# A change to a kernel

A Trainium2 kernel in raw Bass. Each change is traced through the code before it is run; then its result is given, and at the end why.

## The inputs

From the reference program:

~~~python
D_MODEL = 1024
BATCH = 1
SEQ = 256
DEPTH = 2
CHUNK = 128
EPS = 1e-6
A_GROUPS = 4
A_GROUP_DIM = 128
A_WIDTH = A_GROUPS * A_GROUP_DIM
B_HEADS = 4
B_KEY_DIM = 64
B_VAL_DIM = 128
B_QK_WIDTH = B_HEADS * B_KEY_DIM
B_V_WIDTH = B_HEADS * B_VAL_DIM
B_GATE_RANK = 16
B_GATE_NORMALIZER = 16.0
EVEN_SPLITS = (A_WIDTH, A_WIDTH, B_QK_WIDTH, B_QK_WIDTH, B_GATE_RANK, B_V_WIDTH, B_V_WIDTH)
EVEN_IN = sum(EVEN_SPLITS)
EVEN_MIX_WIDTH = A_WIDTH + B_V_WIDTH
C_HEADS = 16
C_HEAD_DIM = 64
C_WIDTH = C_HEADS * C_HEAD_DIM
ODD_SPLITS = (C_WIDTH, C_WIDTH, C_WIDTH, C_WIDTH, C_HEADS)
ODD_IN = sum(ODD_SPLITS)
D_FF_DENSE = 2816
N_EXPERTS = 8
TOP_K = 2
D_FF_EXPERT = 3584
N_EVEN = (DEPTH + 1) // 2
N_ODD = DEPTH // 2
GRID_W = 64
CTX_LEN = 256
ROPE_THETA = 10000.0
Q_BLOCK = 128
MLA_HEADS = 4
MLA_Q_RANK = 256
MLA_KV_RANK = 128
MLA_NOPE = 64
MLA_ROPE = 32
MLA_V = 64
DIFF_HEADS = 4
DIFF_QK = 32
DIFF_V = 2 * DIFF_QK
GQA_HEADS = 8
GQA_KV_HEADS = 2
GQA_DIM = 64
def setup_inputs(seed=0):
    out = dict(first_inputs(seed))
    for name, value in second_inputs(seed + 1).items():
        if name != "x":
            out[name + "_2"] = value
    return out
def setup_inputs(seed=0):
    import zlib
    import numpy as np
    out = dict(_drawn_inputs(seed))
    spreads = {}
    factors = {'even_ln_b': 3.379,
     'odd_q_g': 4.427,
     'odd_k_g': 4.613,
     'g_attn_pre_2': 2.837,
     'g_mla_q_2': 8.0,
     'g_mla_kv_2': 6.627,
     'lambda_q2_2': 4.157,
     'lambda_k2_2': 7.056,
     'g_diff_sub_2': 12.034,
     'g_gqa_q_2': 8.0,
     'g_gqa_k_2': 8.0,
     'g_ffn_post_2': 2.896,
     'lambda_q1_2': 4.005,
     'lambda_k1_2': 8.0}
    for name, (base, spread) in spreads.items():
        noise = np.random.default_rng([zlib.crc32(name.encode()), seed]).standard_normal(out[name].shape)
        drawn = base * np.exp(spread * noise) if base else spread * noise
        out[name] = __import__('jax').numpy.asarray(drawn.astype(out[name].dtype))
    for name, factor in factors.items():
        out[name] = (out[name] * factor).astype(out[name].dtype)
    return out
~~~

## The kernel

This version passes the check below. Parts that the changes do not touch are left out, as marked.

~~~python
from contextlib import ExitStack
import numpy as np
import concourse.bass as bass
from concourse import mybir
ALU = mybir.AluOpType
ACT = mybir.ActivationFunctionType
AX = mybir.AxisListType
F32 = mybir.dt.float32
F32R = mybir.dt.float32r
U32 = mybir.dt.uint32
P = 128
D = 1024
KT = D // P
T = 256
CHUNK = 128
EPS = 1e-6
PACK = KT * P
A_W, B_QK, B_V, RANK = 512, 256, 512, 16
CLAMP = 70.0
SUB = 32
C_HEADS = 16
FF = 2816
FF_STEPS = FF // P
N_EXP, FF_EXP = 8, 3584
EXP_STEPS = FF_EXP // P
MOE_STEPS = N_EXP * EXP_STEPS
GRID_W = 64
ROPE_THETA = 10000.0
MLA_QK = 96
MLA_SCALE = 96.0 ** -0.5
DIFF_SCALE = 32.0 ** -0.5
LAMBDA_INIT = [0.8 - 0.6 * float(np.exp(-0.3 * l)) for l in range(2)]
RING = 6
AHEAD = 5
N_EVEN_IN, N_ODD_IN, N_IN, N_IN_KV, N_ADA = 21, 33, 16, 8, 48
SECTIONS = [("ada0", N_ADA), ("ada1", N_ADA), ("even_in", N_EVEN_IN), ("even_o", 8), ("even_ffn", 3 * FF_STEPS),
            ("odd_in", N_ODD_IN), ("odd_o", 8), ("router", 1), ("moe", 3 * MOE_STEPS)]
for _l in range(2):
    SECTIONS += [(f"in{_l}", N_IN), (f"kvb{_l}", 1), (f"qb{_l}", 1), (f"out{_l}", 8), (f"ffn{_l}", 3 * FF_STEPS)]
START, _n = {}, 0
for _name, _count in SECTIONS:
    START[_name] = _n
    _n += _count
N_PACKS = _n
COUNT = dict(SECTIONS)
def stream_order():
    def all_of(*names):
        return [(START[n], COUNT[n]) for n in names]
    order = all_of("ada0", "ada1", "even_in", "even_o", "even_ffn", "odd_in", "odd_o", "router", "moe")
    for _ in ("context", "latents"):
        order += all_of("in0", "kvb0", "qb0", "out0", "ffn0")
    order += [(START["in1"], N_IN_KV), (START["kvb1"], 1)]
    order += all_of("in1", "kvb1", "qb1", "out1", "ffn1")
    merged = []
    for s, n in order:
        if merged and sum(merged[-1]) == s:
            merged[-1] = (merged[-1][0], merged[-1][1] + n)
        else:
            merged.append((s, n))
    return merged
TOTAL = sum(n for _, n in stream_order())
VEC = {}
_n = 0
for _name, _count in ([("zero", 1), ("one", 1), ("eps", 1), ("eps64", 1),
                       ("g_even_mix", 8), ("g_even_ffn", 8), ("g_odd_mix", 8), ("g_odd_ffn", 8), ("g_final", 8),
                       ("head_g", 4), ("gate_bias", 2), ("odd_q_g", 1), ("odd_k_g", 1), ("forget_bias", 1),
                       ("cond", 16)]
                      + [(f"{n}{l}", c) for l in range(2) for n, c in
                         (("g_attn_pre", 8), ("g_attn_post", 8), ("g_ffn_pre", 8), ("g_ffn_post", 8), ("b_ada", 48),
# ... lines 70 to 73 left out
N_VEC = _n
MAT = {}
# ... lines 76 to 82 left out
N_MAT = _n
class Seen:
    def __init__(self):
        self.count = {}
    def next(self, sem, n=1):
        self.count[sem.name] = self.count.get(sem.name, 0) + n
        return self.count[sem.name]
    def now(self, sem):
        return self.count.get(sem.name, 0)
def build(nc, w_packs, vecs, mats, x_t, ctx_t, w_s_t, b_s_row, ln_g_row, ln_b_row, gate_up, out_t):
    with ExitStack() as stack:
        def sb(name, shape, dt=F32):
            return stack.enter_context(nc.sbuf_tensor(name, shape, dt))
        made = {}
        def ev(name):
            if name not in made:
                made[name] = stack.enter_context(nc.semaphore(name))
            return made[name]
        raw = sb("raw", [P, RING, PACK])
        w_hi = sb("w_hi", [P, RING, PACK], F32R)
        w_lo = sb("w_lo", [P, RING, PACK], F32R)
        lat = sb("lat", [P, KT, T])
        con = sb("con", [P, KT, T])
        h_hi = sb("h_hi", [P, KT, T], F32R)
        h_lo = sb("h_lo", [P, KT, T], F32R)
        tmp = sb("tmp", [P, KT, T])
        sq = sb("sq", [P, KT, T])
        vec = sb("vec", [P, N_VEC])
        mat = sb("mat", [P, N_MAT])
        rs = sb("rs", [P, T])
        prob = sb("prob", [P, 2, 512])
        prob_t = sb("prob_t", [P, 2, 4 * T])
        logit = sb("logit", [P, 2, T])
        sg = sb("sg", [P, 2, T])
        prod = sb("prod", [P, 2, T])
        f_hi = sb("f_hi", [P, 2, T], F32R)
        f_lo = sb("f_lo", [P, 2, T], F32R)
        mod = sb("mod", [P, 2, N_ADA, 2])
        gains = sb("gains", [P, 2, 4, KT, 2])
        small = sb("small", [P, 64])
        cond_s = sb("cond_s", [P, KT, 2])
        cond_hi = sb("cond_hi", [P, KT, 2], F32R)
        cond_lo = sb("cond_lo", [P, KT, 2], F32R)
        neg_lam = sb("neg_lam", [P, 2])
        g_sub = sb("g_sub", [P, 2])
        arena = sb("arena", [P, 11264])
        def V(name, j=None):
            a, n = VEC[name]
            return vec[:, a:a + n] if j is None else vec[:, a + j:a + j + 1]
        def M(name):
            a, n = MAT[name]
            return mat[:, a:a + n]
        at = [0]
        def part(*shape, start=None):
            if start is not None:
                at[0] = start
            n = int(np.prod(shape))
            a = arena[:, at[0]:at[0] + n]
            at[0] += n
            assert at[0] <= 11264
            if len(shape) == 2:
                a = a.rearrange("p (a b) -> p a b", b=shape[1])
            if len(shape) == 3:
                a = a.rearrange("p (a b c) -> p a b c", b=shape[1], c=shape[2])
            return a
        U = part(4, T, start=0)
        VA = part(2, A_W)
        VN = part(2, A_W)
        QT = part(2, T)
        KTT = part(2, T)
        VB = part(2, B_V)
        OG = part(4, T)
        G = part(2, T)
        GX = part(2, T)
        EK = part(2, 8, P)
        QQ = part(2, T)
        QI = part(2, P)
        KD = part(2, P)
        WS = part(4, P)
        BS = part(4, P)
        LNG, LNB = prob_t[:, 0, 0:A_W], prob_t[:, 0, A_W:2 * A_W]
        ATS = prob_t[:, 1, :].rearrange("p (a b c) -> p a b c", a=2, b=4)
        KDT = prob[:, 0, 0:2 * P].rearrange("p (a b) -> p a b", a=2)
        ST = prob[:, 0, 2 * P:4 * P].rearrange("p (a b) -> p a b", a=2)
        GUP = prob[0:RANK, 1, 0:B_QK]
        GLR = logit[:, 0, :]
        OQ = part(8, T, start=0)
        OK = part(8, T)
        OV = part(2, D)
        OO = part(8, T)
        OC = part(T)
        ONC = part(T)
        OF = part(T)
        GB = part(8, T, start=0)
        RL = part(2, P, start=2048)
        GATE = part(2, N_EXP)
        GATE2 = part(2, N_EXP)
        GT = part(T)
        KM = part(4, 2 * T, start=0)
        KD2 = part(2, 2 * T)
        KG = part(2 * T)
        VM = part(4, 256)
        VD = part(4, 256)
        VG = part(4, 128)
        QM = part(4, T)
        QD = part(2, T)
        QG = part(4, T)
        ZR = part(8, T)
        KPE = part(T)
        psum = [stack.enter_context(nc.psum_tensor(f"bank{b}", [P, 512], F32)) for b in range(8)]
        def half(b, j):
            return psum[b][:, j * T:(j + 1) * T]
        raw_in = [ev(f"raw_in{j}") for j in range(RING)]
        hi_done, lo_done, pack_used = ev("hi_done"), ev("lo_done"), ev("pack_used")
        block = stack.enter_context(nc.Block())
        def odd_heads():
            return [dict(h=h, row=64 * (h % 2), k=64, q=lambda c, h=h: OQ[64 * (h % 2):64 * (h % 2) + 64, h // 2, c * P:(c + 1) * P],
                         keys=lambda n, h=h: OK[64 * (h % 2):64 * (h % 2) + 64, h // 2, 0:n],
                         v=lambda s, h=h: OV[:, s, h * 64:(h + 1) * 64],
                         out=(6 + (h // 2) % 2, 64 * (h % 2), 0), last=h % 2 == 1, tile=h // 2) for h in range(C_HEADS)]
# ... lines 203 to 227 left out
        def heads_and_keys(kind):
            if kind == "odd":
                return odd_heads(), lambda c: c + 1
            if kind == "context":
                return block2_heads(T, 2), lambda c: 2
            return block2_heads(0, 4), lambda c: 4
        ROPED = [("rot_mla", "cos_mla", "sin_mla", MLA_QK, QM[0:MLA_QK, 0:2, :]),
# ... lines 235 to 242 left out
        def _(sp):
# ... lines 244 to 246 left out
            def load(first, c, it, slot, wait):
                if wait:
                    sp.wait_ge(lo_done, c)
                sp.dma_start(raw[:, slot, :], w_packs[it]).then_inc(raw_in[slot], 16)
            for first, count in stream_order():
                done = 0
                while done < count:
# ... lines 254 to 264 left out
                    if n == RING:
                        sp.dma_start(mat[:], mats).then_inc(ev("mat_in"), 16)
                        sp.dma_start(lat[:].rearrange("p k t -> p (k t)"), x_t).then_inc(ev("lat_in"), 16)
                        sp.dma_start(con[:].rearrange("p k t -> p (k t)"), ctx_t).then_inc(ev("con_in"), 16)
# ... lines 269 to 278 left out
        def _(pe):
            seen = Seen()
            pos = [0]
            lin = [0]
            def mm3(out, a_hi, a_lo, first, last, w_slot, cols, swap=False, check=False):
                hi, lo = w_hi[:, w_slot, cols], w_lo[:, w_slot, cols]
                for n, (x, y) in enumerate(((hi, a_hi), (hi, a_lo), (lo, a_hi))):
                    if swap:
                        x, y = y, x
                    ins = pe.matmul(out, x, y, start=first and n == 0, stop=last and n == 2, skip_group_check=check)
                return ins
            def linear(kt=KT, tokens=False, rhs=(h_hi, h_lo)):
                s = pos[0] % RING
                pe.wait_ge(lo_done, pos[0] + 1)
                if lin[0] >= 2:
                    pe.wait_ge(ev("lin_read"), lin[0] - 1)
# ... lines 295 to 301 left out
                else:
                    for k in range(kt):
                        ins = mm3(half(b, 0), rhs[0][:, k, :], rhs[1][:, k, :], k == 0, k == kt - 1, s,
                                  slice(k * P, (k + 1) * P))
                ins.then_inc(pack_used, 1)
                pos[0] += 1
                lin[0] += 1
            def lin_all_read():
                pe.wait_ge(ev("lin_read"), lin[0])
            def norm_sum(tiles=KT):
                for k in range(tiles):
                    if k % 2 == 0:
                        pe.wait_ge(ev("squares"), seen.next(ev("squares")))
                    ins = pe.matmul(half(6, 0), M("ones"), sq[:, k, :], start=k == 0, stop=k == tiles - 1)
                ins.then_inc(ev("sum_ready"), 1)
            def ffn(steps):
                base = pos[0]
                up_base = seen.now(ev("act_ready"))
                def up(s, par, p):
                    if not isinstance(s, int) or up_base + s >= 2:
                        pe.wait_ge(ev("act_ready"), up_base + s - 1)
                    for w in range(2):
                        pe.wait_ge(lo_done, p + w + 1)
                        slot = (base + (3 * par[1] - 1 if par[1] else 0) + w) % RING
                        for k in range(KT):
                            ins = mm3(half(4 + par[0], w), h_hi[:, k, :], h_lo[:, k, :], k == 0, k == KT - 1,
                                      slot, slice(k * P, (k + 1) * P))
                        ins.then_inc(pack_used, 1)
                def down(s, par, p, first=False, last=False):
                    pe.wait_ge(lo_done, p + 1)
                    pe.wait_ge(ev("act_ready"), up_base + s + 1)
                    slot = (base + par[1]) % RING
                    for m in range(KT):
                        ins = mm3(half(m // 2, m % 2), f_hi[:, par[0], :], f_lo[:, par[0], :],
                                  first and m % 2 == 0, last, slot, slice(m * P, (m + 1) * P), check=True)
                    ins.then_inc(pack_used, 1)
                up(0, (0, 0), base)
                up(1, (1, 1), base + 2)
# ... lines 340 to 348 left out
            def attention(kind):
# ... lines 350 to 368 left out
                def turn(u):
                    i, c = units[u]
                    pe.wait_ge(ev("prob_ready"), seen.now(ev("prob_ready")) + u + 1)
                    if u >= 2:
                        pe.wait_ge(ev("prob_t_ready"), seen.now(ev("prob_t_ready")) + u - 1)
                    for s in range(n_keys(c)):
                        ins = pe.transpose(psum[2 + u % 2][:, s * P:(s + 1) * P], prob[:, u % 2, s * P:(s + 1) * P], M("ident"))
                    ins.then_inc(ev("turned"), 1)
# ... lines 377 to 385 left out
                    for s in range(ns):
                        c0 = 0 if n_keys(0) > s else 1
                        ins = pe.matmul(psum[bank][row:row + 64, w * T + c0 * P:(w + 1) * T], hd["v"](s), pt[:, s, c0 * P:T],
                                        start=s == 0, stop=s == ns - 1)
                    ins.then_inc(ev("value_done"), 1)
                scores(0)
                for u in range(len(units)):
                    if u + 1 < len(units):
                        scores(u + 1)
                    turn(u)
                    if u % 2 == 0 and u >= 2:
                        values(u // 2 - 1)
                values(len(heads) - 1)
                seen.next(ev("exp_done"), len(units))
                seen.next(ev("prob_ready"), len(units))
                seen.next(ev("prob_t_ready"), len(units))
                seen.next(ev("pair_read"), sum(h["last"] for h in heads))
            pe.wait_ge(ev("cond_ready"), seen.next(ev("cond_ready")))
            def ada(j, p, col):
                pe.wait_ge(lo_done, p + 1)
                for k in range(KT):
                    ins = mm3(psum[7][:, col], cond_hi[:, k, :], cond_lo[:, k, :], k == 0, k == KT - 1, j,
                              slice(k * P, (k + 1) * P))
                ins.then_inc(pack_used, 1)
            with pe.Fori(0, 2 * N_ADA // RING) as i:
                for j in range(RING):
                    ada(j, i * RING + j, bass.ds(i * (2 * RING) + 2 * j, 2))
            pos[0] = 2 * N_ADA
            pe.wait_ge(ev("mat_in"), 16)
            pe.wait_ge(ev("lam_prod"), seen.next(ev("lam_prod")))
            pe.matmul(psum[6][:, 0:4], M("ones")[0:32, :], small[0:32, 0:4], start=True, stop=True).then_inc(ev("lam_sum"), 1)
            norm_sum()
            pe.wait_ge(ev("h_ready"), seen.next(ev("h_ready"), KT))
            for n in range(N_EVEN_IN):
                linear(tokens=5 <= n < 13)
            lin_all_read()
            pe.wait_ge(ev("gup_in"), 16)
            for t in range(2):
                ins = pe.matmul(half(6, t), GUP[:, t * P:(t + 1) * P], GLR[0:RANK, :], start=True, stop=True)
            ins.then_inc(ev("gate_done"), 1)
            pe.wait_ge(ev("vn_ready"), 1)
            pe.wait_ge(ev("ws_ready"), 1)
            for g in range(4):
                for c in range(2):
                    ins = pe.matmul(psum[2 + g // 2][:, (g % 2) * T + c * P:(g % 2) * T + (c + 1) * P],
                                    VN[:, c, g * P:(g + 1) * P], WS[:, g, :], start=True, stop=True)
            ins.then_inc(ev("spatial_done"), 1)
            pe.wait_ge(ev("decays_ready"), 1)
            for t in range(2):
                ins = pe.transpose(psum[7][:, t * P:(t + 1) * P], KD[:, t, :], M("ident"))
            ins.then_inc(ev("kd_turned"), 1)
            for par in range(2):
# ... lines 438 to 500 left out
            for l in range(2):
                for stream in ("context", "latents"):
# ... lines 503 to 517 left out
                    lin_all_read()
                    pe.wait_ge(lo_done, pos[0] + 1)
                    s = pos[0] % RING
                    for h in range(4):
# ... lines 522 to 524 left out
                    for tk in range(2):
# ... lines 526 to 528 left out
                        ins = pe.matmul(half(6, tk), h_hi[:, 0, tt], vl, start=False, stop=True)
                    ins.then_inc(pack_used, 1)
                    pos[0] += 1
                    if not only_kv:
                        pe.wait_ge(lo_done, pos[0] + 1)
                        s = pos[0] % RING
                        for h in range(4):
                            for k in range(2):
                                ins = mm3(half(2 + h // 2, h % 2), h_hi[:, 1 + k, :], h_lo[:, 1 + k, :], k == 0, k == 1, s,
                                          slice((2 * h + k) * P, (2 * h + k + 1) * P))
                        ins.then_inc(pack_used, 1)
                        pos[0] += 1
                    if stream == "latents":
# ... lines 542 to 565 left out
        def _(act):
# ... lines 567 to 570 left out
            def A(out, in_, func, **kw):
                return act.activation(out, in_, func, **kw)
            def step(ins):
                steps[0] += 1
                ins.then_inc(ev("act_step"), 1)
            def settle():
                act.wait_ge(ev("act_step"), steps[0])
            def wait(name, n=1):
                act.wait_ge(ev(name), seen.next(ev(name), n))
            def split_at(p, slot, turn, reuse):
                act.wait_ge(raw_in[slot], 16 * turn + 16)
                if reuse:
                    act.wait_ge(pack_used, p - RING + 1)
                    act.wait_ge(lo_done, p - RING + 1)
                A(w_hi[:, slot, :], raw[:, slot, :], ACT.Copy).then_inc(hi_done, 1)
            def split_to(p):
                while nsplit[0] < min(p, TOTAL):
                    n = nsplit[0]
                    split_at(n, n % RING, n // RING, n >= RING)
                    nsplit[0] += 1
            def lin_wait():
                split_to(2 * N_ADA + nlin_pos[0] + AHEAD)
                nlin_pos[0] += 1
                act.wait_ge(pack_used, 2 * N_ADA + nlin_pos[0])
                b = 4 + nlin[0] % 2
                nlin[0] += 1
                return b
            nlin_pos = [0]
            nffn = [0]
            def fm(out, func=ACT.Copy, **kw):
                b = lin_wait()
                A(out, half(b, 0), func, **kw).then_inc(ev("lin_read"), 1)
            def tm(out, func=ACT.Copy, **kw):
                b = lin_wait()
                A(out, half(b, 0).rearrange("p (a b) -> p a b", a=2), func, **kw).then_inc(ev("lin_read"), 1)
            def rsqrt_of(out, in_, scale, bias, sem):
                step(A(out, in_, ACT.Ln, scale=scale, bias=bias))
                settle()
                A(out, out, ACT.Exp, scale=-0.5).then_inc(sem, 1)
            def norm(x, shift=None):
                for k in range(0, KT, 2):
                    A(sq[:, k:k + 2, :], x[:, k:k + 2, :], ACT.Square).then_inc(ev("squares"), 1)
                wait("sum_ready")
                rsqrt_of(rs[:], half(6, 0), 1.0 / D, V("eps"), ev("rs_ready"))
                if shift is not None:
                    for k in range(KT):
                        wait("scaled")
                        A(h_hi[:, k, :], tmp[:, k, :], ACT.Identity, bias=shift(k)).then_inc(ev("h_hi_ready"), 1)
            def split_tmp():
                for k in range(KT):
                    wait("scaled")
                    A(h_hi[:, k, :], tmp[:, k, :], ACT.Copy).then_inc(ev("h_hi_ready"), 1)
            def skip_linears(n):
                for _ in range(n):
                    split_to(2 * N_ADA + nlin_pos[0] + AHEAD)
                    nlin_pos[0] += 1
                    nlin[0] += 1
            def ffn(n_steps):
# ... lines 629 to 632 left out
                def one(s, par, off, it):
                    act.wait_ge(pack_used, first + 2 if isinstance(s, int) and s == 0 else s * 3 + (first + 1))
                    if not isinstance(s, int) or base + s >= 2:
                        act.wait_ge(ev("act_ready"), base + s - 1)
                    A(sg[:, par, :], half(4 + par, 0), ACT.Silu).then_inc(ev("silu_done"), 1)
                    for j in range(3):
                        p = p0 + off + j
                        if isinstance(s, int) and p >= TOTAL:
                            continue
                        slot = p % RING
                        split_at(it * RING + p if it is not None else p, slot,
                                 (it + p // RING) if it is not None else p // RING, True)
# ... lines 645 to 656 left out
            def attention(kind):
                heads, n_keys = heads_and_keys(kind)
                for u in range(2 * len(heads) + 1):
                    if u < 2 * len(heads):
                        n = n_keys(u % 2) * P
                        wait("max_ready")
                        src = logit[:, u % 2, 0:n] if kind == "odd" else psum[u % 2][:, 0:n]
                        A(prob[:, u % 2, 0:n], src, ACT.Exp, bias=small[:, 8 + u % 2:9 + u % 2],
                          accum_out=small[:, 10 + u % 2:11 + u % 2]).then_inc(ev("exp_done"), 1)
                    if u >= 1:
                        v = u - 1
                        c, i = v % 2, v // 2
                        ns = n_keys(c)
                        wait("turned")
                        if i >= 2:
                            act.wait_ge(ev("value_done"), seen.now(ev("value_done")) + i - 1)
                        out = prob_t[:, i % 2, :].rearrange("p (s t) -> p s t", t=T)[:, 0:ns, c * P:(c + 1) * P]
                        A(out, psum[2 + v % 2][:, 0:ns * P].rearrange("p (s t) -> p s t", t=P), ACT.Copy)\
                            .then_inc(ev("prob_t_ready"), 1)
                seen.next(ev("value_done"), len(heads))
            act.wait_ge(ev("vec_in"), 16)
            A(cond_s[:].rearrange("p k s -> p (k s)"), V("cond"), ACT.Silu).then_inc(ev("cond_silu"), 1)
            split_to(RING)
            with act.Fori(0, (2 * N_ADA - RING) // RING) as i:
                for j in range(RING):
                    split_at(i * RING + (RING + j), j, i + 1, True)
            nsplit[0] = 2 * N_ADA
            split_to(2 * N_ADA + AHEAD)
            wait("lam_sum")
            A(small[:, 4:8], psum[6][:, 0:4], ACT.Exp).then_inc(ev("lam_exp"), 1)
            act.wait_ge(ev("lat_in"), 16)
            norm(lat, lambda k: V("zero"))
            fm(GLR)
            for t in range(2):
                fm(QT[:, t, :], scale=0.125)
            for t in range(2):
                fm(KTT[:, t, :])
            for t in range(4):
                tm(VB[:, :, t * P:(t + 1) * P])
            for t in range(4):
                tm(VA[:, :, t * P:(t + 1) * P], ACT.Gelu_apprx_tanh)
            for t in range(4):
                fm(U[:, t, :], ACT.Gelu_apprx_tanh)
            for t in range(4):
                fm(OG[:, t, :], ACT.Silu)
            wait("gate_done")
# ... lines 703 to 745 left out
            for t in range(8):
                fm(OO[:, t, :], ACT.Sigmoid)
            act.wait_ge(ev("lin_read"), nlin[0])
            A(OF[0:C_HEADS], OF[0:C_HEADS], ACT.Identity, bias=V("forget_bias")[0:C_HEADS]).then_inc(ev("f_ready"), 1)
            wait("abs_ready")
# ... lines 751 to 774 left out
            for l in range(2):
                for s, (stream, x) in enumerate((("context", con), ("latents", lat))):
# ... lines 777 to 779 left out
                    if (l, s) == (0, 0):
                        act.wait_ge(ev("con_in"), 16)
                        wait("x_ready")
                    norm(x, lambda k: mod[:, l, k, col:col + 1])
# ... lines 784 to 791 left out
                    if not only_kv:
# ... lines 793 to 796 left out
                        for t in range(4):
                            fm(ZR[:, 2 + t, :])
                    act.wait_ge(ev("lin_read"), nlin[0])
                    n = 2 if only_kv else 8
                    A(sq[:, 0:n, :], ZR[:, 0:n, :], ACT.Square).then_inc(ev("squares"), 1)
# ... lines 802 to 813 left out
                    n = 1 if only_kv else 3
                    A(h_hi[:, 0:n, :], tmp[:, 0:n, :], ACT.Copy).then_inc(ev("latents_hi"), 1)
                    split_to(2 * N_ADA + nlin_pos[0] + AHEAD)
                    nlin_pos[0] += 1
                    act.wait_ge(pack_used, 2 * N_ADA + nlin_pos[0])
                    for b in range(2):
                        A(KM[0:64, 2 * b:2 * b + 2, k0:k0 + T], psum[b][0:64, :].rearrange("p (a t) -> p a t", a=2), ACT.Copy)\
# ... lines 821 to 823 left out
                    if not only_kv:
                        split_to(2 * N_ADA + nlin_pos[0] + AHEAD)
                        nlin_pos[0] += 1
                        act.wait_ge(pack_used, 2 * N_ADA + nlin_pos[0])
                        for b in range(2):
                            A(QM[0:MLA_QK, 2 * b:2 * b + 2, :], psum[2 + b][0:MLA_QK, :].rearrange("p (a t) -> p a t", a=2),
                              ACT.Copy, scale=MLA_SCALE).then_inc(ev("qm_ready"), 1)
                    if only_kv:
                        wait("context_keys_ready")
# ... lines 833 to 841 left out
                    for m in range(KT):
                        fm(ZR[:, m, :])
                    act.wait_ge(ev("lin_read"), nlin[0])
                    norm(ZR)
                    wait("x_ready")
                    norm(x, lambda k: mod[:, l, 24 + k, col:col + 1])
                    ffn(FF_STEPS)
                    act.wait_ge(pack_used, 2 * N_ADA + nlin_pos[0])
                    for b in range(4):
                        step(A(ZR[:, 2 * b:2 * b + 2, :], psum[b][:, :].rearrange("p (a t) -> p a t", a=2), ACT.Copy))
# ... lines 852 to 855 left out
        def _(v):
# ... lines 857 to 861 left out
            def step(ins):
                steps[0] += 1
                ins.then_inc(ev("dve_step"), 1)
            def settle():
                v.wait_ge(ev("dve_step"), steps[0])
            def link(ins):
                step(ins)
                settle()
            def wait(name, n=1):
                v.wait_ge(ev(name), seen.next(ev(name), n))
            def split_at(p, slot, reuse):
                v.wait_ge(hi_done, p + 1)
                if reuse:
                    v.wait_ge(pack_used, p - RING + 1)
                v.tensor_tensor(w_lo[:, slot, :], raw[:, slot, :], w_hi[:, slot, :].bitcast(F32), ALU.subtract)\
                    .then_inc(lo_done, 1)
            def split_to(p):
                while nsplit[0] < min(p, TOTAL):
                    n = nsplit[0]
                    split_at(n, n % RING, n >= RING)
                    nsplit[0] += 1
            def norm(x, gain, shift=None, out=None):
# ... lines 884 to 894 left out
                for k in range(KT):
                    wait("h_hi_ready")
                    v.scalar_tensor_tensor(h_lo[:, k, :], tmp[:, k, :], shift(k), h_hi[:, k, :].bitcast(F32), ALU.add,
                                           ALU.subtract).then_inc(ev("h_ready"), 1)
            def low_part(k):
                wait("h_hi_ready")
                v.tensor_tensor(h_lo[:, k, :], tmp[:, k, :], h_hi[:, k, :].bitcast(F32), ALU.subtract)\
                    .then_inc(ev("h_ready"), 1)
            def others_read(n):
                for _ in range(n):
                    split_to(2 * N_ADA + npos[0] + AHEAD)
                    npos[0] += 1
                    nlin[0] += 1
            def add_linears(x):
                for m in range(KT):
                    split_to(2 * N_ADA + npos[0] + AHEAD)
                    npos[0] += 1
                    v.wait_ge(pack_used, 2 * N_ADA + npos[0])
                    b = 4 + nlin[0] % 2
                    nlin[0] += 1
                    v.tensor_tensor(x[:, m, :], x[:, m, :], half(b, 0), ALU.add).then_inc(ev("lin_read"), 1)
                v.wait_ge(ev("lin_read"), nlin[0])
                v.sem_inc(ev("x_ready"), 1)
            def ffn(n_steps, gated=False):
# ... lines 919 to 922 left out
                def one(s, par, off, it, e=None):
                    v.wait_ge(ev("silu_done"), base + s + 1)
                    if not isinstance(s, int) or base + s >= 2:
                        v.wait_ge(pack_used, s * 3 + (start - 1))
                    v.tensor_tensor(prod[:, par, :], sg[:, par, :], half(4 + par, 1), ALU.mult).then_inc(ev("prod_done"), 1)
                    v.wait_ge(ev("prod_done"), base + s + 1)
                    if e is not None:
                        v.tensor_tensor(prod[:, par, :], prod[:, par, :], GB[:, e, :], ALU.mult).then_inc(ev("gated"), 1)
                        v.wait_ge(ev("gated"), base - FF_STEPS + s + 1)
                    v.tensor_copy(f_hi[:, par, :], prod[:, par, :]).then_inc(ev("f_hi_done"), 1)
                    v.wait_ge(ev("f_hi_done"), base + s + 1)
                    v.tensor_tensor(f_lo[:, par, :], prod[:, par, :], f_hi[:, par, :].bitcast(F32), ALU.subtract)\
# ... lines 935 to 959 left out
            def log_sigmoid(x, t, out, n):
                v.scalar_tensor_tensor(t, x, -1.0, x, ALU.mult, ALU.min).then_inc(ev("abs_ready"), 1)
                wait("softplus_ready")
                link(v.scalar_tensor_tensor(out, x, 0.0, t, ALU.min, ALU.subtract))
            def attention(kind, pair_done):
# ... lines 965 to 967 left out
                def merged(i):
                    v.wait_ge(ev("value_done"), seen.now(ev("value_done")) + i + 1)
                    pair_done(heads[i])
                for u in range(total + 3):
                    if u < total:
# ... lines 973 to 976 left out
                        if kind == "odd":
# ... lines 978 to 980 left out
                            if c:
                                step(v.tensor_copy(logit[:, 1, 0:P], psum[u % 2][:, 0:P]))
                            link(v.tensor_tensor(logit[:, c, d:d + P], psum[u % 2][:, d:d + P], M("mask_add"), ALU.add))
                            src = logit[:, c, 0:n]
                        elif u >= 2:
                            v.wait_ge(ev("exp_done"), seen.now(ev("exp_done")) + u - 1)
                        v.tensor_reduce(small[:, 8 + u % 2:9 + u % 2], src, AX.X, ALU.max, negate=True).then_inc(ev("max_ready"), 1)
                    if 1 <= u <= total:
                        w = u - 1
                        n = n_keys(w % 2) * P
                        v.wait_ge(ev("exp_done"), seen.now(ev("exp_done")) + w + 1)
                        link(v.reciprocal(small[:, 12 + w % 2:13 + w % 2], small[:, 10 + w % 2:11 + w % 2]))
                        v.tensor_scalar(prob[:, w % 2, 0:n], prob[:, w % 2, 0:n], small[:, 12 + w % 2:13 + w % 2], None, ALU.mult)\
                            .then_inc(ev("prob_ready"), 1)
                    if u >= 4 and u % 2 == 0 and heads[u // 2 - 2]["last"]:
                        merged(u // 2 - 2)
                seen.next(ev("exp_done"), total)
                seen.next(ev("value_done"), len(heads))
            wait("cond_silu")
            link(v.tensor_copy(cond_hi[:], cond_s[:]))
            v.tensor_tensor(cond_lo[:], cond_s[:], cond_hi[:].bitcast(F32), ALU.subtract).then_inc(ev("cond_ready"), 1)
            v.wait_ge(ev("vec_in"), 16)
            for l in range(2):
                lam = V(f"lambdas{l}")
                ins = v.tensor_tensor(small[0:32, 2 * l:2 * l + 2], lam[0:32, 0:2], lam[0:32, 2:4], ALU.mult)
                if l == 1:
                    ins.then_inc(ev("lam_prod"), 1)
            split_to(RING)
            with v.Fori(0, (2 * N_ADA - RING) // RING) as i:
                for j in range(RING):
                    split_at(i * RING + (RING + j), j, True)
            nsplit[0] = 2 * N_ADA
            split_to(2 * N_ADA + AHEAD)
            wait("lam_exp")
            for l in range(2):
                link(v.tensor_tensor(neg_lam[:, l:l + 1], small[:, 4 + 2 * l + 1:6 + 2 * l], small[:, 4 + 2 * l:5 + 2 * l], ALU.subtract))
                link(v.tensor_scalar(neg_lam[:, l:l + 1], neg_lam[:, l:l + 1], -LAMBDA_INIT[l], None, ALU.add))
                link(v.tensor_scalar(g_sub[:, l:l + 1], V(f"g_sub{l}"), 1.0 - LAMBDA_INIT[l], None, ALU.mult))
                v.wait_ge(pack_used, 2 * N_ADA)
                src = psum[7][:, l * 96:(l + 1) * 96].rearrange("p (m s) -> p m s", s=2)
                link(v.tensor_tensor(mod[:, l, :, :], src, V(f"b_ada{l}").unsqueeze(2).to_broadcast([P, N_ADA, 2]), ALU.add))
                def g(name):
                    return V(name).unsqueeze(2).to_broadcast([P, KT, 2])
                link(v.scalar_tensor_tensor(gains[:, l, 0], mod[:, l, 8:16, :], 1.0, g(f"g_attn_pre{l}"), ALU.add, ALU.mult))
                link(v.tensor_tensor(gains[:, l, 1], mod[:, l, 16:24, :], g(f"g_attn_post{l}"), ALU.mult))
                link(v.scalar_tensor_tensor(gains[:, l, 2], mod[:, l, 32:40, :], 1.0, g(f"g_ffn_pre{l}"), ALU.add, ALU.mult))
                link(v.tensor_tensor(gains[:, l, 3], mod[:, l, 40:48, :], g(f"g_ffn_post{l}"), ALU.mult))
            v.wait_ge(ev("mat_in"), 16)
            v.wait_ge(ev("ws_in"), 16)
            v.tensor_tensor(WS, WS, M("mask01").unsqueeze(1).to_broadcast([P, 4, P]), ALU.mult).then_inc(ev("ws_ready"), 1)
            norm(lat, lambda k: V("g_even_mix", k), lambda k: V("zero"))
            others_read(N_EVEN_IN)
            v.wait_ge(ev("lin_read"), nlin[0])
            for c in range(2):
                link(v.bn_stats(small[:, 32 + 6 * c:38 + 6 * c], VA[:, c, :]))
                link(v.bn_aggr(small[:, 48 + 2 * c:50 + 2 * c], small[:, 32 + 6 * c:38 + 6 * c]))
            v.tensor_copy(small[:, 16:18], small[:, 49:52:2]).then_inc(ev("var_ready"), 1)
# ... lines 1038 to 1069 left out
            link(v.tensor_tensor(VN, VN, LNG.unsqueeze(1).to_broadcast([P, 2, A_W]), ALU.mult))
            v.tensor_tensor(VN, VN, LNB.unsqueeze(1).to_broadcast([P, 2, A_W]), ALU.add).then_inc(ev("vn_ready"), 1)
            wait("exps_ready", 4)
            for t in range(2):
# ... lines 1074 to 1112 left out
            def add_down():
                v.wait_ge(pack_used, 2 * N_ADA + npos[0])
                for b in range(4):
                    step(v.tensor_tensor(lat[:, 2 * b:2 * b + 2, :], lat[:, 2 * b:2 * b + 2, :],
                                         psum[b][:, :].rearrange("p (a t) -> p a t", a=2), ALU.add))
                settle()
                v.sem_inc(ev("x_ready"), 1)
# ... lines 1120 to 1131 left out
            def odd_pair(hd):
                t = hd["tile"]
                v.tensor_tensor(tmp[:, t, :], half(hd["out"][0], 0), OO[:, t, :], ALU.mult).then_inc(ev("pair_read"), 1)
            attention("odd", odd_pair)
            v.wait_ge(ev("pair_read"), seen.next(ev("pair_read"), 8))
            def hand_on():
                for k in range(KT):
                    v.sem_inc(ev("scaled"), 1)
                for k in range(KT):
                    low_part(k)
# ... lines 1142 to 1150 left out
            top = small[:, 32:48].rearrange("p (t n) -> p t n", t=2)
            v.tensor_tensor(small[:, 24:26].unsqueeze(2), top[:, :, 1:2], top[:, :, 0:1], ALU.subtract).then_inc(ev("top_diff"), 1)
            wait("top_exp")
            link(v.tensor_scalar(small[:, 26:28], small[:, 24:26], 1.0, None, ALU.add))
# ... lines 1155 to 1173 left out
            for l in range(2):
                for s, (stream, x) in enumerate((("context", con), ("latents", lat))):
# ... lines 1176 to 1219 left out
                    def pair(hd):
                        t, b = hd["tile"], hd["out"][0]
                        if hd["kind"] == "diff":
                            link(v.tensor_scalar(sq[:, 4 + t, :], half(b, 1), neg_lam[:, l:l + 1], None, ALU.mult))
                            v.tensor_tensor(tmp[:, t, :], half(b, 0), sq[:, 4 + t, :], ALU.add).then_inc(ev("pair_read"), 1)
                        else:
                            v.tensor_copy(tmp[:, t, :], half(b, 0)).then_inc(ev("pair_read"), 1)
# ... lines 1227 to 1230 left out
                    link(v.scalar_tensor_tensor(tmp[:, 2:4, :], tmp[:, 2:4, :], g_sub[:, l:l + 1], sq[:, 2:4, :], ALU.mult, ALU.mult))
                    hand_on()
                    others_read(KT)
                    def post(which):
                        norm(ZR, lambda k: gains[:, l, which, k, col:col + 1])
                        link(v.tensor_tensor(x[:], x[:], tmp[:], ALU.add))
                        v.sem_inc(ev("x_ready"), 1)
                    post(1)
                    norm(x, lambda k: gains[:, l, 2, k, col:col + 1], lambda k: mod[:, l, 24 + k, col:col + 1])
                    ffn(FF_STEPS)
                    post(3)
            v.sem_inc(ev("out_ready"), 1)
def _column_packs(w):
    k, n = w.shape
    pad = -n % P
    if pad:
        w = np.concatenate([w, np.zeros((k, pad), w.dtype)], axis=1)
    return w.reshape(KT, P, -1, P).transpose(2, 1, 0, 3).reshape(-1, P, PACK)
def _fill_ffn(out, w1, w3, w2):
    up = [[a.reshape(-1, KT, P, a.shape[-1] // P, P) for a in (w1, w3)]][0]
    n_exp, per = up[0].shape[0], up[0].shape[3]
    n = n_exp * per
    dest = out.reshape(-1, P, KT, P)
    for w in range(2):
        for e in range(n_exp):
            src = up[w][e].transpose(2, 1, 0, 3)
            for f in range(per):
                s = e * per + f
                at = w if s == 0 else 3 * s - 1 + w
                dest[at] = src[f]
    rows = w2.reshape(-1, P, D)
    for s in range(n):
        out[3 * s + 4 if s < n - 1 else 3 * n - 1] = rows[s]
def _weight_packs(a):
    packs = np.zeros((N_PACKS, P, PACK), np.float32)
    def put(name, values):
        packs[START[name]:START[name] + values.shape[0]] = values
    for l in range(2):
        put(f"ada{l}", _column_packs(a["w_ada_2"][l]))
    w = a["even_w_in"][0]
    u, v, q, k, g, vb, og = np.split(w, np.cumsum([A_W, A_W, B_QK, B_QK, RANK, B_V])[:6], axis=1)
    put("even_in", np.concatenate([_column_packs(x) for x in (g, q, k, vb, v, u, og)]))
    put("even_o", _column_packs(a["even_w_o"][0]))
    w = a["odd_w_in"][0]
    q, k, v, og, f = np.split(w, [D, 2 * D, 3 * D, 4 * D], axis=1)
    put("odd_in", np.concatenate([_column_packs(x) for x in (f, q, k, v, og)]))
    put("odd_o", _column_packs(a["odd_w_o"][0]))
    put("router", _column_packs(a["odd_router"][0]))
    def ffn(name, w1, w3, w2):
        _fill_ffn(packs[START[name]:START[name] + COUNT[name]], w1, w3, w2)
    ffn("even_ffn", a["even_ffn_w1"][0], a["even_ffn_w3"][0], a["even_ffn_w2"][0])
    ffn("moe", a["odd_exp_w1"][0], a["odd_exp_w3"][0], a["odd_exp_w2"][0])
    for l in range(2):
        w = a["w_in_2"][l]
        qa, kva, dq, dk, dv, gq, gk, gv = np.split(w, np.cumsum([256, 160, 256, 256, 256, 512, 128])[:7], axis=1)
        ckv, kpe = kva[:, :128], kva[:, 128:]
        kpe = np.concatenate([np.zeros((D, 64), w.dtype), kpe], axis=1)
        gq = gq.reshape(D, 2, 4, 64).transpose(0, 2, 1, 3).reshape(D, 512)
        put(f"in{l}", np.concatenate([_column_packs(x) for x in (ckv, kpe, dk, gk, dv, gv, qa, dq, gq)]))
        packs[START[f"kvb{l}"], :, 0:512] = a["w_mla_kvb_2"][l]
        qb = a["w_mla_qb_2"][l].reshape(2, P, 4, MLA_QK).transpose(1, 2, 0, 3)
# ... lines 1292 to 1295 left out
def _vectors(a):
    vec = np.zeros((P, N_VEC), np.float32)
    def put(name, values):
        at, n = VEC[name]
        values = np.asarray(values).reshape(-1)
        rows = values.size // n
        vec[0:rows, at:at + n] = values.reshape(n, rows).T
# ... lines 1303 to 1312 left out
    put("odd_q_g", np.tile(a["odd_q_g"][0], 2))
    put("odd_k_g", np.tile(a["odd_k_g"][0], 2))
    put("forget_bias", a["odd_forget_bias"][0])
    put("cond", np.stack([a["c_2"][0], a["c_ctx_2"]]).reshape(2, KT, P).transpose(1, 0, 2))
    for l in range(2):
# ... lines 1318 to 1320 left out
        for name, key in (("g_gqa_q", "g_gqa_q_2"), ("g_gqa_k", "g_gqa_k_2"), ("g_sub", "g_diff_sub_2")):
            put(f"{name}{l}", np.tile(a[key][l], 2))
        put(f"lambdas{l}", np.stack([a[f"lambda_{n}_2"][l] for n in ("q1", "q2", "k1", "k2")]))
    return vec
def _matrices():
    mat = np.zeros((P, N_MAT), np.float32)
    def put(name, values):
        at, n = MAT[name]
        mat[0:values.shape[0], at:at + values.shape[1]] = values
# ... lines 1330 to 1341 left out
        row, col = (token // GRID_W).astype(np.float32), (token % GRID_W).astype(np.float32)
# ... lines 1343 to 1357 left out
    put("iota", np.tile(np.arange(N_EXP), (P, 1)))
    put("head_id", np.eye(C_HEADS))
    return mat
def _feature_major(x):
    return np.ascontiguousarray(x.T.reshape(KT, P, T).transpose(1, 0, 2)).reshape(P, KT * T)
def kernel(**inputs):
# ... lines 1364 to 1379 left out
    args = [nc.dram_tensor(n, x.shape, F32, kind="ExternalInput").ap() for n, x in arrays.items()]
    out = nc.dram_tensor("out_t", (P, KT * T), F32, kind="ExternalOutput").ap()
# ... lines 1382 to 1386 left out
~~~

## The check

Each version is built for the chip and then run in the instruction-level simulator with its race detector on. The run must end, and the outputs must be finite and agree with the reference within bounds. A version can fail by a data race, a semaphore race, a deadlock, NaN or inf, wrong values, a read of memory that it has not written, or a refusal by the build. The simulator fills memory that was never written with NaN and refuses most reads of bytes that still belong to an earlier tile. The race detector takes semaphore waits and drains, with what follows from them, as order. Queue order serves between TensorE's matmuls and transposes, except in the row-tile case below; on another engine it does not order a compute instruction's write after an earlier compute instruction's read, whatever the distance. It also counts as data races, when nothing orders them, two engines on one PSUM bank and 32-partition quadrant, reads included; two matmuls from different row tiles of one tiling mode into one bank and quadrant; and two Pool instructions in which different Q7 cores both read or both write the same 16 partitions, the cores being counted from each operand's start partition. A wait on an engine's compute instruction covers its earlier compute instructions. Most reads of SBUF or PSUM bytes last written under another tensor's name are refused, padding included.

## Change 1, to the kernel above

~~~diff
--- before.py
+++ after.py
@@ -42,6 +42,7 @@
     START[_name] = _n
     _n += _count
 N_PACKS = _n
+ADA_GROUPS = 2 * N_ADA // 4
 COUNT = dict(SECTIONS)
 def stream_order():
     def all_of(*names):
@@ -112,17 +113,15 @@
         rs = sb("rs", [P, T])
         prob = sb("prob", [P, 2, 512])
         prob_t = sb("prob_t", [P, 2, 4 * T])
-        logit = sb("logit", [P, 2, T])
-        sg = sb("sg", [P, 2, T])
-        prod = sb("prod", [P, 2, T])
+        logit_sg = sb("logit_sg_prod", [P, 6 * T])
+        logit, sg, prod = (logit_sg[:, n * 2 * T:(n + 1) * 2 * T].rearrange("p (a t) -> p a t", t=T) for n in range(3))
         f_hi = sb("f_hi", [P, 2, T], F32R)
         f_lo = sb("f_lo", [P, 2, T], F32R)
         mod = sb("mod", [P, 2, N_ADA, 2])
         gains = sb("gains", [P, 2, 4, KT, 2])
         small = sb("small", [P, 64])
         cond_s = sb("cond_s", [P, KT, 2])
-        cond_hi = sb("cond_hi", [P, KT, 2], F32R)
-        cond_lo = sb("cond_lo", [P, KT, 2], F32R)
+        ada_rows = logit_sg[0:2, :].rearrange("p (g c) -> p g c", c=512)
         neg_lam = sb("neg_lam", [P, 2])
         g_sub = sb("g_sub", [P, 2])
         arena = sb("arena", [P, 11264])
@@ -145,6 +144,8 @@
             if len(shape) == 3:
                 a = a.rearrange("p (a b c) -> p a b c", b=shape[1], c=shape[2])
             return a
+        cond_hi, cond_lo = (h[:].rearrange("p k t -> p (k t)")[:, 0:KT * P].rearrange("p (k m) -> p k m", m=P)
+                            for h in (h_hi, h_lo))
         U = part(4, T, start=0)
         VA = part(2, A_W)
         VN = part(2, A_W)
@@ -401,17 +402,34 @@
                 seen.next(ev("prob_t_ready"), len(units))
                 seen.next(ev("pair_read"), sum(h["last"] for h in heads))
             pe.wait_ge(ev("cond_ready"), seen.next(ev("cond_ready")))
-            def ada(j, p, col):
-                pe.wait_ge(lo_done, p + 1)
-                for k in range(KT):
-                    ins = mm3(psum[7][:, col], cond_hi[:, k, :], cond_lo[:, k, :], k == 0, k == KT - 1, j,
-                              slice(k * P, (k + 1) * P))
-                ins.then_inc(pack_used, 1)
-            with pe.Fori(0, 2 * N_ADA // RING) as i:
-                for j in range(RING):
-                    ada(j, i * RING + j, bass.ds(i * (2 * RING) + 2 * j, 2))
+            def ada(g, j, p):
+                if not isinstance(g, int) or g >= 3:
+                    pe.wait_ge(ev("ada_row"), g - 2)
+                for q in range(4):
+                    pe.wait_ge(lo_done, p + q + 1)
+                    for t in range(2):
+                        k = 2 * q + t
+                        ins = mm3(psum[4 + j % 3][:, :], cond_hi[:, k, :], cond_lo[:, k, :], k == 0, k == KT - 1, (4 * j + q) % RING,
+                                  slice(t * 512, (t + 1) * 512), swap=True)
+                    ins.then_inc(pack_used, 1)
+            def ada_turn(g, j):
+                pe.wait_ge(ev("ada_row"), g + 1)
+                for q in range(4):
+                    col = bass.ds(g * 8 + 2 * q, 2)
+                    ins = pe.matmul(psum[7][:, col], ada_rows[0:2, j % 3, q * P:(q + 1) * P], M("ident")[0:2, 0:2],
+                                    start=True, stop=True)
+                ins.then_inc(ev("ada_turned"), 1)
+            ada(0, 0, 0)
+            pe.wait_ge(ev("mat_in"), 16)
+            for g in (1, 2):
+                ada(g, g, 4 * g)
+                ada_turn(g - 1, g - 1)
+            with pe.Fori(1, ADA_GROUPS // 3) as i:
+                for j in range(3):
+                    ada(i * 3 + j, j, i * 12 + 4 * j)
+                    ada_turn(i * 3 + (j - 1), (j - 1) % 3)
+            ada_turn(ADA_GROUPS - 1, 2)
             pos[0] = 2 * N_ADA
-            pe.wait_ge(ev("mat_in"), 16)
             pe.wait_ge(ev("lam_prod"), seen.next(ev("lam_prod")))
             pe.matmul(psum[6][:, 0:4], M("ones")[0:32, :], small[0:32, 0:4], start=True, stop=True).then_inc(ev("lam_sum"), 1)
             norm_sum()
@@ -677,11 +695,22 @@
             act.wait_ge(ev("vec_in"), 16)
             A(cond_s[:].rearrange("p k s -> p (k s)"), V("cond"), ACT.Silu).then_inc(ev("cond_silu"), 1)
             split_to(RING)
-            with act.Fori(0, (2 * N_ADA - RING) // RING) as i:
-                for j in range(RING):
-                    split_at(i * RING + (RING + j), j, i + 1, True)
-            nsplit[0] = 2 * N_ADA
-            split_to(2 * N_ADA + AHEAD)
+            def ada_row(g, j):
+                act.wait_ge(pack_used, g * 4 + 4)
+                if not isinstance(g, int) or g >= 3:
+                    act.wait_ge(ev("ada_turned"), g - 2)
+                A(ada_rows[0:2, j, :], psum[4 + j][0:2, :], ACT.Copy).then_inc(ev("ada_row"), 1)
+            split_to(4 + AHEAD)
+            for g in range(3):
+                ada_row(g, g)
+                split_to(4 * g + 8 + AHEAD)
+            with act.Fori(0, ADA_GROUPS // 3 - 1) as i:
+                for j in range(3):
+                    ada_row(i * 3 + (3 + j), j)
+                    for q in range(4):
+                        n = 12 + 4 + AHEAD + 4 * j + q
+                        split_at(i * 12 + n, n % RING, i * 2 + n // RING, True)
+            nsplit[0] = 2 * N_ADA + 4 + AHEAD
             wait("lam_sum")
             A(small[:, 4:8], psum[6][:, 0:4], ACT.Exp).then_inc(ev("lam_exp"), 1)
             act.wait_ge(ev("lat_in"), 16)
@@ -997,8 +1026,10 @@
                 seen.next(ev("exp_done"), total)
                 seen.next(ev("value_done"), len(heads))
             wait("cond_silu")
-            link(v.tensor_copy(cond_hi[:], cond_s[:]))
-            v.tensor_tensor(cond_lo[:], cond_s[:], cond_hi[:].bitcast(F32), ALU.subtract).then_inc(ev("cond_ready"), 1)
+            cond = cond_s[:].unsqueeze(2).to_broadcast([P, KT, P // 2, 2])
+            hi, lo = (a.rearrange("p k (r s) -> p k r s", s=2) for a in (cond_hi, cond_lo))
+            link(v.tensor_copy(hi, cond))
+            v.tensor_tensor(lo, cond, hi.bitcast(F32), ALU.subtract).then_inc(ev("cond_ready"), 1)
             v.wait_ge(ev("vec_in"), 16)
             for l in range(2):
                 lam = V(f"lambdas{l}")
@@ -1016,7 +1047,7 @@
                 link(v.tensor_tensor(neg_lam[:, l:l + 1], small[:, 4 + 2 * l + 1:6 + 2 * l], small[:, 4 + 2 * l:5 + 2 * l], ALU.subtract))
                 link(v.tensor_scalar(neg_lam[:, l:l + 1], neg_lam[:, l:l + 1], -LAMBDA_INIT[l], None, ALU.add))
                 link(v.tensor_scalar(g_sub[:, l:l + 1], V(f"g_sub{l}"), 1.0 - LAMBDA_INIT[l], None, ALU.mult))
-                v.wait_ge(pack_used, 2 * N_ADA)
+                v.wait_ge(ev("ada_turned"), ADA_GROUPS)
                 src = psum[7][:, l * 96:(l + 1) * 96].rearrange("p (m s) -> p m s", s=2)
                 link(v.tensor_tensor(mod[:, l, :, :], src, V(f"b_ada{l}").unsqueeze(2).to_broadcast([P, N_ADA, 2]), ALU.add))
                 def g(name):
@@ -1246,6 +1277,8 @@
     if pad:
         w = np.concatenate([w, np.zeros((k, pad), w.dtype)], axis=1)
     return w.reshape(KT, P, -1, P).transpose(2, 1, 0, 3).reshape(-1, P, PACK)
+def _wide_packs(w):
+    return w.reshape(4, 2, P, -1, 512).transpose(3, 0, 2, 1, 4).reshape(-1, P, PACK)
 def _fill_ffn(out, w1, w3, w2):
     up = [[a.reshape(-1, KT, P, a.shape[-1] // P, P) for a in (w1, w3)]][0]
     n_exp, per = up[0].shape[0], up[0].shape[3]
@@ -1266,7 +1299,7 @@
     def put(name, values):
         packs[START[name]:START[name] + values.shape[0]] = values
     for l in range(2):
-        put(f"ada{l}", _column_packs(a["w_ada_2"][l]))
+        put(f"ada{l}", _wide_packs(a["w_ada_2"][l]))
     w = a["even_w_in"][0]
     u, v, q, k, g, vb, og = np.split(w, np.cumsum([A_W, A_W, B_QK, B_QK, RANK, B_V])[:6], axis=1)
     put("even_in", np.concatenate([_column_packs(x) for x in (g, q, k, vb, v, u, og)]))
~~~

### Trace

1. The diff, in order.
- Adds `ADA_GROUPS` = 2*48//4 = 24.
- `logit`, `sg` and `prod` become views of one tensor [P, 1536]. `ada_rows` is its partitions 0:2, as 3 slots of 512.
- `cond_hi` and `cond_lo` become [P, 8, 128] views of `h_hi` and `h_lo`.
- PE: `ada(g, j, p)` writes bank 4 + j % 3. `ada_turn` writes bank 7. Semaphores are `lo_done`, `ada_row`, `ada_turned` and `pack_used`. The `mat_in` wait moves up.
- ACT: `ada_row` copies banks 4..6 into `ada_rows`. Its pack splits are interleaved with those copies, ending with `nsplit[0] = 2 * N_ADA + 4 + AHEAD`.
- DVE: broadcast copy into `cond_hi` and `cond_lo`. The wait before bank 7 is read becomes `ada_turned` >= 24.
- Host: `_wide_packs` for the two ada sections.

2. Pack layout. `w_ada` is [1024, 6144], reshaped (4, 2, 128, 12, 512) and transposed to (12, 4, 128, 2, 512), giving 48 packs of [128, 1024] per layer. Pack 4g+q holds contraction tiles 2q and 2q+1 for 512 columns. PE uses `k = 2 * q + t` with columns t*512, which matches. `g * 8 + 2 * q` = 2*(4g+q), so group 12 starts at column 96, where the reader's `l * 96` begins. The values are placed correctly.

3. New operands. The stationary operand `cond_hi[:, k, :]` has 128 columns alternating the two conditions, so output rows 0 and 1 are the two wanted. The moving operand has 512 columns and the output is one 2 KiB bank, the limit the Trainium skill gives on its PSUM page. `cond_s[:].unsqueeze(2)` broadcast to [P, 8, 64, 2] matches `hi` in shape. `ada_turn` takes a [2, 128] stationary operand and a [2, 2] identity, giving [128, 2]. All of these have legal shapes. Each `start=True` in bank 7 clears bits but not data, and each column pair is written by a single matmul, so earlier columns survive.

4. PE slots. For p = 12i+4j+q the slot is (4j+q) % 6, since 12i is a multiple of 6. The first groups use 0..3, 4,5,0,1 and 2..5. PE's `Fori(1, 8)` covers g = 3..23, so `ada` supplies 24*4 = 96 increments of `pack_used`.

5. Are the shared banks and rows ordered? `ada(3)` writes bank 4 after `ada_row` >= 1, so row 0 has been read. `ada(23)` waits for 21, which is group 20, the earlier user of bank 6. ACT's `ada_row(3)` waits `ada_turned` >= 1, so slot 0 was read before it is overwritten; `ada_row(23)` waits for 21. `ada_turn(g)` waits `ada_row` >= g+1. The lambda matmul in bank 6 follows `ada_turn(23)`, which waited for 24 rows. Bank and row reuse both have their waits.

6. `mat_in` on PE now comes after `ada(0)`. SP issues `mat` at n == RING, part of whose surroundings is left out. `lo_done` for the first packs depends on raw loads, ACT and DVE, and `ada(0)` needs only packs 0..3. The printed lines show no dependence of that load on a later PE event.

7. ACT's split counts before its loop. `split_to(4 + AHEAD)` covers packs 0..8. Pack 8 needs `pack_used` >= 3, which `ada(0)` provides. The three trips then reach 13, 17 and 21. Pack 12, after `ada_row(0)`, needs `pack_used` >= 7. PE reaches that inside `ada(1)`, with packs 4..6 already split. Pack 20 needs 15, inside `ada(3)`, whose `ada_row` >= 1 has been met. The start moves.

8. ACT's loop, first trip. `Fori(0, 7)` with i = 0, j = 0: `ada_row(3)` waits `pack_used` >= 16. The splits then take n = 21..24 and need `pack_used` >= 16..19. PE supplies 17..19 in `ada(4)`, which needs `ada_row` >= 2 only. `ada_turn(3)`, before it on the queue, needs `ada_row` >= 4, already issued. A middle trip, i = 3, j = 1: `ada_row(13)` waits for 56, and splits 61..64 need 56..59, of which `ada(14)` supplies 57..59. Each trip asks for up to three packs of the next group.

9. Last trip: is there a next group? With i = 6, j = 2, `ada_row(23, 2)` waits `pack_used` >= 96, the last ada increment. The splits take n = 12+4+5+8+q = 29..32, so p = 101..104. In `split_at`, `act.wait_ge(pack_used, p - RING + 1)` asks for:
- p = 101: 96, met;
- p = 102: 97;
- p = 103: 98;
- p = 104: 99.
The end value 105 agrees with `2 * N_ADA + 4 + AHEAD`, so this count is really executed. The old code stopped with `split_to(2 * N_ADA + AHEAD)`, whose last pack 100 needed only 95.

10. Who can supply the 97th increment? After `ada_turn(23)`, PE waits `lam_prod`, issues the lambda matmul, then enters `norm_sum()`, whose k = 0 trip waits on `squares`. Only after that and `h_ready` does the first `linear()` use pack 96 and increment `pack_used`. The first squares come from `norm(lat, ...)` on ACT, placed after the loop, after `wait("lam_sum")` and after the Exp. ACT stands inside the loop at p = 102 and never gets there.

11. Can DVE break the cycle? DVE splits low parts to 101, the last needing `pack_used` >= 95, then stops at `wait("lam_exp")`, which ACT signals only after the loop. DVE never increments `pack_used`. SP loads the raw packs and does not increment it either. No other engine increments it. ACT waits for PE's pack 96, PE waits for ACT's squares, and DVE waits for ACT's Exp.

12. Could the loop bounds be read otherwise? The unchanged DVE loop `Fori(0, 15)` must cover packs 6..95 and set `nsplit` to 96, so the upper bound is exclusive, giving seven ACT trips. Pack 102 is therefore in the last trip on any schedule.

13. Remaining places. `GLR`, `sg` and `prod` are written well after the rows were turned. `cond_hi` in `h_hi` is rewritten only by the later norm, after all ada matmuls. DVE reads bank 7 after 24 turns. None of these gives an earlier fault.

14. Weighing. Layout, bank reuse and operands close on printed waits. The end of the modulation phase does not: ACT splits four packs ahead of a group that does not exist, and needs `pack_used` >= 97 before it may issue the work that lets PE produce it. No engine timing changes this. The forecast is a hang near the end of the ada phase, before any output is written.

Verdict before the run: it deadlocks (chance of passing: 3 in 100).

### Result

The version deadlocked.

~~~text
DeadlockException: Deadlock detected!
simulate(): machine quiescent with 40 timeline(s) still parked — deadlock:
  core 0 I-12056: parked on SemWait { wait: SyncWait { sync_type: semaphore, id: 160, ant_name: Some("lam_exp"), wait_mode: sem_ge_imm, wait_value: Some(1), wait_reg: None }, receive_overhead_ns: 7 }
  core 0 I-15261: parked on SemWait { wait: SyncWait { sync_type: semaphore, id: 96, ant_name: Some("barrier_Pool_Activation_PE_DVE_SP_gather"), wait_mode: sem_ge_imm, wait_value: Some(4), wait_reg: None }, receive_overhead_ns: 8 }
  core 0 I-15269: parked on SemWait { wait: SyncWait { sync_type: semaphore, id: 107, ant_name: Some("lo_done"), wait_mode: sem_ge_reg, wait_value: None, wait_reg: Some("SP_tmp_77") }, receive_overhead_ns: 0 }
  core 0 I-614: parked on SemWait { wait: SyncWait { sync_type: semaphore, id: 125, ant_name: Some("squares"), wait_mode: sem_ge_imm, wait_value: Some(1), wait_reg: None }, receive_overhead_ns: 29 }
[cut]
~~~

## Trying a fix

Steps 9 to 11 found it: ACT's last trip splits packs 101 to 104, and pack 102 needs `pack_used` >= 97. The message shows the waits behind it, `lam_exp` >= 1 and `squares` >= 1; it is cut before ACT's own line. The splits must end at pack 100.

~~~diff
--- before.py
+++ after.py
@@ -705,5 +705,5 @@
                 ada_row(g, g)
                 split_to(4 * g + 8 + AHEAD)
-            with act.Fori(0, ADA_GROUPS // 3 - 1) as i:
+            with act.Fori(0, ADA_GROUPS // 3 - 2) as i:
                 for j in range(3):
                     ada_row(i * 3 + (3 + j), j)
@@ -711,5 +711,8 @@
                         n = 12 + 4 + AHEAD + 4 * j + q
                         split_at(i * 12 + n, n % RING, i * 2 + n // RING, True)
-            nsplit[0] = 2 * N_ADA + 4 + AHEAD
+            nsplit[0] = 2 * N_ADA - 8 + AHEAD
+            for g in range(ADA_GROUPS - 3, ADA_GROUPS):
+                ada_row(g, g % 3)
+                split_to(min(4 * g + 8, 2 * N_ADA) + AHEAD)
             wait("lam_sum")
             A(small[:, 4:8], psum[6][:, 0:4], ACT.Exp).then_inc(ev("lam_exp"), 1)
~~~

Six trips end at pack 92, so `nsplit[0]` is 93. Group 21 then splits 93 to 96, needing `pack_used` up to 91 from `ada(22)`; group 22 splits 97 to 100, needing up to 95 from `ada(23)`. Group 23 splits nothing, and ACT reaches the Exp and the squares. The end value 101 is the old one. A race or value fault later in the kernel could have been hidden, but the reuse waits recount correctly. Chance of passing: 89 in 100.

The patched version passed the check.

The run confirms that ending the splits at pack 100 removes the deadlock and that no second fault was hidden; the patched version was not run on a chip. The patch cures the fault and adds no order: every group up to 21 keeps its split-ahead, and group 22 still splits four packs. It gives up one loop trip, written out as three groups. The sentence above that the splits must end at pack 100 is too strict: pack 101 asks only for `pack_used` >= 96, which `ada(23)` supplies, and pack 102 is the first whose count cannot be met. The patch ends at pack 100 as the old code did.

## Why change 1 failed

The deciding rule comes from the code: a wait may not need an increment that is issued only after the waiter moves on. The Trainium skill's page on debugging hangs lists unsatisfiable semaphore waits as a cause, so a chip would hang too (not run). Before the change, `split_to(2 * N_ADA + AHEAD)` ended at pack 100, whose wait for 95 the ada phase could meet.

The trace in hindsight. The forecast was right, by the real cause; steps 9 to 11 decided it. Step 8 makes a false statement: "`ada_turn(3)`, before it on the queue, needs `ada_row` >= 4". In PE's loop `ada(4)` comes after `ada_turn(2)`, which needs 3, and `ada_turn(3)` follows `ada(4)`. That trip still moves. Step 6 leans on SP's partly left-out `mat` load; the parked `squares` wait, which lies after `mat_in` on PE, settles that doubt. The patched version keeps the layout, bank and row reuse that steps 2 to 5 cleared.

To carry over. When a loop refills a ring some packs ahead of its consumer, compute the consumer count that the last trip waits for. Then check that it can be reached without any signal that the waiting engine gives only after that wait, directly or through another engine.
